# A change to a kernel

A Trainium2 kernel in Tile. Each change is traced through the code before it is run; then its result is given, and at the end why.

## The inputs

From the reference program:

~~~python
D_MODEL = 1024
BATCH = 1
SEQ = 512
DEPTH = 1
RET_HEADS = 8
RET_DK = 64
RET_DV = 128
DN_HEADS = 8
DN_DK = 128
DN_DV = 128
CHUNK = 128
SHORT_CONV = 4
FFN_CONV = 3
D_FF = 2816
ROPE_BASE = 10000.0
EPS = 1e-6
GN_EPS = 1e-5
RET_QK = RET_HEADS * RET_DK
RET_V = RET_HEADS * RET_DV
DN_QK = DN_HEADS * DN_DK
DN_V = DN_HEADS * DN_DV
SPLITS = (RET_QK, RET_QK, RET_V, RET_V, DN_QK, DN_QK, DN_V, DN_V, DN_HEADS, DN_HEADS, D_MODEL, D_MODEL)
D_IN = sum(SPLITS)
DN_CONV_CH = 2 * DN_QK + DN_V
kernel_name = "retention_gated_deltanet_convffn_hybrid"
_drawn_inputs = setup_inputs
def setup_inputs(seed: int = 0) -> dict:
    key = jax.random.key(seed)
    ks = jax.random.split(key, 20)
    f32 = jnp.float32
    nrm = lambda k, shape, s: jax.random.normal(k, shape, f32) * s
    dt = jnp.exp(jax.random.uniform(ks[6], (DEPTH, DN_HEADS), f32, np.log(1e-3), np.log(1e-1)))
    return {
        "x": jax.random.normal(ks[0], (BATCH, SEQ, D_MODEL), f32),
        "g_mix": 1.0 + nrm(ks[1], (DEPTH, D_MODEL), 0.05),
        "w_in": nrm(ks[2], (DEPTH, D_MODEL, D_IN), D_MODEL ** -0.5),
        "ret_norm_g": 1.0 + nrm(ks[3], (DEPTH, RET_V), 0.05),
        "dn_conv_w": nrm(ks[4], (DEPTH, SHORT_CONV, DN_CONV_CH), SHORT_CONV ** -0.5),
        "dn_a_log": jnp.log(jax.random.uniform(ks[5], (DEPTH, DN_HEADS), f32, 1.0, 16.0)),
        "dn_dt_bias": dt + jnp.log(-jnp.expm1(-dt)),
        "dn_norm_g": 1.0 + nrm(ks[7], (DEPTH, DN_DV), 0.05),
        "w_ret_br": nrm(ks[8], (DEPTH, RET_V, D_MODEL), RET_V ** -0.5),
        "w_dn_br": nrm(ks[9], (DEPTH, DN_V, D_MODEL), DN_V ** -0.5),
        "w_o": nrm(ks[10], (DEPTH, D_MODEL, D_MODEL), D_MODEL ** -0.5),
        "g_ffn": 1.0 + nrm(ks[11], (DEPTH, D_MODEL), 0.05),
        "w_up": nrm(ks[12], (DEPTH, D_MODEL, 2 * D_FF), D_MODEL ** -0.5),
        "ffn_conv_w": nrm(ks[13], (DEPTH, FFN_CONV, 2 * D_FF), FFN_CONV ** -0.5),
        "ffn_conv_b": nrm(ks[14], (DEPTH, 2 * D_FF), 0.01),
        "w_down": nrm(ks[15], (DEPTH, D_FF, D_MODEL), D_FF ** -0.5),
        "g_final": 1.0 + nrm(ks[16], (D_MODEL,), 0.05),
    }
def setup_inputs(seed=0):
    import zlib
    import numpy as np
    out = dict(_drawn_inputs(seed))
    spreads = {}
    factors = {'ret_norm_g': 3.634, 'dn_norm_g': 3.374, 'ffn_conv_b': 8.0}
    for name, (base, spread) in spreads.items():
        noise = np.random.default_rng([zlib.crc32(name.encode()), seed]).standard_normal(out[name].shape)
        drawn = base * np.exp(spread * noise) if base else spread * noise
        out[name] = __import__('jax').numpy.asarray(drawn.astype(out[name].dtype))
    for name, factor in factors.items():
        out[name] = (out[name] * factor).astype(out[name].dtype)
    return out
~~~

## The kernel

This version passes the check below. Parts that the changes do not touch are left out, as marked.

~~~python
import heapq
import math
from contextlib import ExitStack
import numpy as np
import concourse.bacc as bacc
import concourse.bass as bass
import concourse.tile as tile
from concourse import bass_utils, mybir
F32 = mybir.dt.float32
F32R = mybir.dt.float32r
AF = mybir.ActivationFunctionType
ALU = mybir.AluOpType
PSUM = bass.MemoryType.PSUM
DRAM = bass.MemoryType.DRAM
P = 128
T = 512
D = 1024
NT = T // P
KT = D // P
H = 8
RDK = 64
DFF = 2816
NF = DFF // P
EPS = 1e-6
GN_EPS = 1e-5
DK_SCALE = 128 ** -0.5
RQ, RK, RV, RG, DQ, DK_, DV_, DZ, DB, GR, GD = (
    0, 512, 1024, 2048, 3072, 4096, 5120, 6144, 7168, 7184, 8208)
# ... lines 29 to 38 stand in the diff
        for h in range(4 * g, 4 * g + 4):
            b += [("c", "w_in", o + h * P) for o in (DK_, DQ, DV_)]
        if g == 0:
            for o in (RQ, RK, RV, RV + 512):
# ... lines 43 to 60 stand in the diff
        self.clock = 0.0
        self.free = {}
        self.tasks = []
        self.n = 0
        self.now = None
        self.done = None
    def issue(self, engine, us):
        at = self.clock if self.now is None else self.now
        self.done = self.free[engine] = max(self.free.get(engine, 0.0), at) + us
    def product(self, us):
        self.clock += us
        self.done = self.clock
    def spawn(self, gen, after=0.0):
        self.n += 1
        heapq.heappush(self.tasks, ((self.clock if self.now is None else self.now) + after, self.n, gen))
    def poll(self):
        while self.tasks and self.tasks[0][0] <= self.clock:
            at, _, gen = heapq.heappop(self.tasks)
            self.now, self.done = at, None
            try:
                more = next(gen) or 0.0
                at = (at if self.done is None else self.done + self.HOP) + more
                self.n += 1
                heapq.heappush(self.tasks, (at, self.n, gen))
            except StopIteration:
                pass
            self.now = None
    def hold(self, cond):
        while not cond():
            self.clock = max(self.clock, self.tasks[0][0])
            self.poll()
# ... lines 92 to 94 left out
        self.order, self.name, self.engine, self.cost = order, name, engine, cost
# ... lines 96 to 109 left out
        self.order, self.engine = order, engine
    def matmul(self, out, lhsT, rhs, start, stop, **kw):
        m = max(lhsT.shape[-1], out.shape[-1])
        if lhsT.dtype == F32R:
            self.order.product(max(256, out.shape[-1]) / 2400)
        else:
            self.order.product(max(2 * m, 4 * out.shape[-1], 64) / 2400)
        self.engine.matmul(out, lhsT, rhs, start=start, stop=stop, **kw)
    def transpose(self, out, in_, identity):
        self.order.product(0.108)
        self.engine.transpose(out, in_, identity)
def body(nc, tc, ctx, io):
    sp = nc.sync
    order = Order()
    spawn, poll, hold = order.spawn, order.poll, order.hold
    vec = Engine(order, "vec", nc.vector, lambda n: 0.08 + 0.00104 * n)
# ... lines 126 to 129 left out
    heap = ctx.enter_context(tc.tile_pool(name="heap", bufs=1))
    wp = ctx.enter_context(tc.tile_pool(name="wp", bufs=1))
    mini = ctx.enter_context(tc.tile_pool(name="mini", bufs=1))
    psp = ctx.enter_context(tc.tile_pool(name="psp", bufs=8, space=PSUM))
    dram = ctx.enter_context(tc.tile_pool(name="dram", bufs=1, space=DRAM))
    mix = ExitStack()
    small = mix.enter_context(tc.tile_pool(name="small", bufs=1))
    late = []
    HEAP, HEAP2, RAWB, WB = 64, 17, 2, 4
    def S(name, dt=F32):
        return heap.tile([P, T], dt, name=name, tag="s", bufs=HEAP)
    def S2(name, dt=F32):
        return late[0].tile([P, T], dt, name=name, tag="s2", bufs=HEAP2)
    def s4(name, n=4, bufs=16):
        return mini.tile([P, n], F32, name=name, tag=f"n{n}", bufs=bufs)
    def PS(name):
        return psp.tile([P, T], F32, name=name, tag="ps")
    def v3(ap, n=4):
        return ap.rearrange("p (n f) -> p n f", n=n)
    def bc(ap, f=P):
        return ap.unsqueeze(2).to_broadcast([ap.shape[0], ap.shape[1], f])
    def ck(n, f=P):
# ... lines 152 to 182 stand in the diff
            return
# ... lines 184 to 190 stand in the diff
        yield
        lo = wp.tile([P, n], F32R, name="wlo", tag="wlo", bufs=WB)
# ... lines 193 to 198 stand in the diff
        count["take"] += 1
        assert BLOCKS[i][0] == kind
        hold(lambda: i in ready)
        hi, lo = ready.pop(i)
        n = 8 if kind == "c" else hi.shape[1] // 512
        return v3(hi, n), v3(lo, n)
    def used():
        spawn(weights(), 0.1)
    def mm3(ps, whi, wlo, xhi, xlo, start, stop):
        pe.matmul(ps, whi, xhi, start=start, stop=False)
        pe.matmul(ps, whi, xlo, start=False, stop=False)
        pe.matmul(ps, wlo, xhi, start=False, stop=stop)
    def dense_c(x, name):
        whi, wlo = take("c")
        ps = PS(name)
        for k in range(KT):
            mm3(ps, whi[:, k], wlo[:, k], x[0][k], x[1][k], k == 0, k == KT - 1)
            poll()
        used()
        return ps
    def dense_c_halves(x, names, ready_half, first=None):
        ws, pss = [], [PS(n) for n in names]
        for hf in range(2):
            c = ck(hf, 256)
            for i, ps in enumerate(pss):
                if hf == 0:
                    ws.append(take("c"))
                for k in range(KT):
                    hold(lambda: ready_half(hf, k))
                    if first and i == 0:
                        first(hf, k)
                    mm3(ps[:, c], ws[i][0][:, k], ws[i][1][:, k], x[0][k][:, c], x[1][k][:, c], k == 0, k == KT - 1)
                    poll()
                if hf:
                    used()
        return pss
    def dense_r(pss, x, k0=0, nb=4, last=KT, done=None, groups=(range(NT),), tail=1):
        blocks = {}
        parts = [ps if isinstance(ps, list) else [(slice(0, T), ps)] for ps in pss]
        def block(i, ts, part=None):
# ... lines 239 to 251 stand in the diff
                block(i, ts)
                if ts is groups[-1]:
                    used()
            for t in ts:
# ... lines 256 to 264 stand in the diff
    ident = cst[:, C_ID:C_ID + P]
    umask = cst[:, C_U:C_U + P]
    ones = const.tile([P, P], F32, name="ones")
    vec.memset(ones, 1.0)
    mhalf = const.tile([P, 4], F32, name="mhalf")
    vec.memset(mhalf, -0.5)
    def rsqrt(out, ms):
        pool.tensor_tensor(out, ms, mhalf[:, :out.shape[1]], ALU.pow)
    def load_rows(src, n, S=S):
        g = [S(f"{n}{i}") for i in range(2)]
        for i in range(2):
            sp.dma_start(g[i], src[ck(i, T)].partition_broadcast(P))
        return g
    def row_scale(ssq, out):
        r = s4("rs", 1)
        vec.scalar_tensor_tensor(r, ssq[:, :1], EPS, ssq[:, 1:], ALU.add, ALU.add)
        yield
        rsqrt(out, r)
    def half_ssq(ssq, i, half, junk):
        if i == 0:
            act.activation(junk, half, AF.Square, scale=1.0 / 32.0, accum_out=ssq[:, i:i + 1])
        else:
            vec.scalar_tensor_tensor(junk, half, 1.0 / 1024.0, half, ALU.mult, ALU.mult, accum_out=ssq[:, i:i + 1])
    def split(dst_hi, dst_lo, src, scale=None):
        if scale is None:
            act.copy(dst_hi, src)
            yield
            vec.tensor_tensor(dst_lo, src, dst_hi.bitcast(F32), ALU.subtract)
        else:
            act.activation(dst_hi, src, AF.Identity, scale=scale)
            yield
            vec.scalar_tensor_tensor(dst_lo, src, scale, dst_hi.bitcast(F32), ALU.mult, ALU.subtract)
    def transpose4(src, name):
        pt = PS(name)
        for n in range(NT):
            pe.transpose(pt[:, ck(n)], src[:, ck(n)], ident)
        return pt
    xv = io["x"].rearrange("(t p) d -> t p d", p=P)
    x_in = [[S(f"x{t}{i}") for i in range(2)] for t in range(NT)]
    alog = const.tile([P, H], F32, name="alog")
    dtb = const.tile([P, H], F32, name="dtb")
    for t in range(NT):
        for i in range(2):
            sp.dma_start(x_in[t][i], xv[t, :, ck(i, T)])
        if t == 0:
# ... lines 310 to 316 stand in the diff
    sp.dma_start(cst2, io["cst"][:, 256:])
    xs_all = [None] * NT
    warm = PS("warm")
    for _ in range(16):
        pe.matmul(warm[:, :P], ones, ones, start=True, stop=True)
    order.clock = 0.0
    def norm_in(t):
        xs = [S(f"xs{t}{i}") for i in range(2)]
        ssq = s4("ssqx", 2)
# ... lines 326 to 328 left out
        rr = s4("rr", 1)
        yield from row_scale(ssq, rr)
        yield
        vec.tensor_scalar(xs[0], x_in[t][0], rr, None, ALU.mult)
        if t < 2:
            act.activation(xs[1], x_in[t][1], AF.Identity, scale=rr)
        else:
            pool.tensor_scalar(xs[1], x_in[t][1], rr, None, ALU.mult)
        xs_all[t] = xs
    for t in range(NT):
        spawn(norm_in(t), (3.4, 4.9, 11.0, 12.6)[t])
    ba_hi = const.tile([P, 8 * 16], F32R, name="ba_hi")
    ba_lo = const.tile([P, 8 * 16], F32R, name="ba_lo")
    spawn(split(ba_hi, ba_lo, prm[:, P_BA:P_BA + P]), 5.5)
    ba_hi, ba_lo = v3(ba_hi, 8), v3(ba_lo, 8)
    for i in range(WB):
        spawn(weights(), (7.0, 13.0, 17.0, 21.0)[i])
    uhi = [S(f"uhi{k}", F32R) for k in range(KT)]
# ... lines 347 to 352 stand in the diff
    def u_half(hf):
        while not (xs_all[2 * hf] and xs_all[2 * hf + 1]):
            yield 0.1
        yield 0.5
        for k2 in range(KT // 2):
            pt = PS("pt")
            for kk in range(2):
                k = 2 * k2 + kk
                for t in range(2):
                    pe.transpose(pt[:, ck(2 * kk + t)], xs_all[2 * hf + t][k // 4][:, ck(k % 4)], ident)
            for kk in range(2):
                spawn(u_split(hf, 2 * k2 + kk, pt[:, ck(kk, 256)]), 0.1)
            yield -0.2
    for hf in range(2):
        spawn(u_half(hf), (4.0, 8.0)[hf])
# ... lines 368 to 448 left out
    def decay_tile(h):
# ... lines 450 to 454 left out
        act.activation(gb, gb, AF.Exp, scale=-1.0)
        yield
        em[h] = gb
    def conv_silu(ps, ci, name):
        w = prm[:, P_CW + 4 * ci:P_CW + 4 * ci + 4]
        acc = S(name)
        act.activation(acc, ps, AF.Identity, scale=w[:, 3:4])
        yield
        for j in (2, 1, 0):
            s = 3 - j
            vec.scalar_tensor_tensor(acc[:, s:], ps[:, :T - s], w[:, j:j + 1], acc[:, s:], ALU.mult, ALU.add)
# ... lines 466 to 470 left out
    NS = GH * NT
    NP = 4 * NS
    tts = [small.tile([P, NT, P], F32, name=f"tt{i}") for i in range(GH)]
    tas = [small.tile([P, NT, 64], F32, name=f"ta{i}") for i in range(2)]
    def clear():
        for tl in tts + tas:
# ... lines 477 to 482 stand in the diff
    heads = [dict(h=h, got=set()) for h in range(H)]
    def k_front(hd, ps):
        h = hd["h"]
        kT = hd["kT"] = yield from conv_silu(ps, 8 + h, f"k{h}")
        yield PW
        pkt = transpose4(kT, "pkt")
        pkk = PS("pkk")
# ... lines 490 to 492 left out
        A = hd["A"] = S(f"A{h}")
        ktok = hd["ktok"] = S(f"ktok{h}")
        ssk = s4("ssk")
        for n in range(NT):
            act.activation(A[:, ck(n)], pkt[:, ck(n)], AF.Square, accum_out=ssk[:, n:n + 1])
        while "G" not in have:
            yield 0.3
        for n in range(NT):
            act.activation(ktok[:, ck(n)], pkt[:, ck(n)], AF.Identity, scale=ekd[:, h, n:n + 1])
        yield -0.9
        vec.tensor_scalar(ssk, ssk, EPS, None, ALU.add)
        rk = s4("rk")
# ... lines 505 to 507 left out
        while h not in em:
# ... lines 509 to 593 left out
    def solve_up(hd, i):
        tt, ta, A = tts[i], tas[i % 2], v3(hd["A"])
# ... lines 596 to 636 left out
    doT = {}
    def scan(hd, i):
# ... lines 639 to 683 left out
        pt = transpose4(o, "pot")
        yield
        d = S(f"doT{h}")
        act.activation(d, pt, AF.Identity, scale=prm[:, P_DG:P_DG + 1])
        doT[h] = d
# ... lines 689 to 709 left out
    def rq_front(t, _, ps):
        x = rotary(ps, t, "qrot")
        yield PW
        pt = transpose4(x, "prqT")
# ... lines 714 to 717 left out
    def rk_front(t, _, ps):
        x = rotary(ps, t, f"krot{t}")
        yield PW
        pt = transpose4(x, "prkT")
# ... lines 722 to 725 left out
    def rv_front(c):
        def done(t, _, ps):
# ... lines 728 to 732 left out
    roT = {}
# ... lines 734 to 742 left out
        for sT, ps in zip(sTs, pss):
# ... lines 744 to 771 left out
        for e, po in enumerate(pos):
            spawn(ret_norm(2 * hp + e, po))
    def ret_norm(h, po):
# ... lines 775 to 780 left out
        rr, var = s4("rgn"), s4("rvar")
# ... lines 782 to 789 left out
        pt = transpose4(ro, "proT")
        yield
        d = S(f"roT{h}")
        act.activation(d, pt, AF.Identity, scale=prm[:, P_RG + h:P_RG + h + 1])
        roT[h] = d
    def ret_back():
        while any(a is None for a in (*rqT, *rkT, *(b for a in rv for b in a))):
            yield 0.3
        for hp in range(4):
            sTs = yield from ret_scores(hp)
            yield from ret_state(hp)
            spawn(ret_out(hp, sTs))
            yield 8.0
    pba = PS("pba")
    def ba_part(hf, k):
        c = ck(hf, 256)
        mm3(pba[:16, c], ba_hi[:, k], ba_lo[:, k], uhi[k][:, c], ulo[k][:, c], k == 0, k == KT - 1)
        if hf and k == KT - 1:
            spawn(decays(pba), 0.2)
    spawn(decay_tiles(range(GH)))
    def dn_front(g):
        for hd in heads[g * GH:(g + 1) * GH]:
            fronts = (k_front, q_front, v_front)
            names = ("pk", "pq", "pv")
            if hd["h"] == 0:
                pss = dense_c_halves(u, names[:2], lambda hf, k: (hf, k) in u_ready, ba_part)
                for f, ps in zip(fronts, pss):
                    spawn(f(hd, ps))
                fronts, names = fronts[2:], names[2:]
            for f, n in zip(fronts, names):
                spawn(f(hd, dense_c(u, n)))
        spawn(solve(g))
    dn_front(0)
# ... lines 823 to 873 stand in the diff
            sp.dma_start(h1[t][i], xv[t, :, ck(i, T)])
    u2hi = [S(f"u2hi{k}", F32R) for k in range(KT)]
    u2lo = [S(f"u2lo{k}", F32R) for k in range(KT)]
    ssqs = [s4("ssq1", 2) for _ in range(NT)]
    def o_done(i):
        def done(t, _, ps):
            vec.tensor_tensor(h1[t][i], ps, h1[t][i], ALU.add)
            yield
            junk = S("junk")
            half_ssq(ssqs[t], i, h1[t][i], junk)
            if i == 0:
                return
            yield
            rr = s4("rr", 1)
            yield from row_scale(ssqs[t], rr)
            yield
            for i2 in range(2):
                xs = S("hs")
                vec.tensor_scalar(xs, h1[t][i2], rr, None, ALU.mult)
                spawn(u2_out(t, i2, xs), 0.6 * (i2 + 1))
        return done
    u2_ready = set()
    def u2_out(t, k4, xs):
        pt = transpose4(xs, "pt")
        yield
        for kk in range(4):
            k = 4 * k4 + kk
            spawn(u2_split(t, k, pt[:, ck(kk)]))
    def u2_split(t, k, ps):
# ... lines 903 to 909 stand in the diff
        acc = S2("acc")
        act.activation(acc, ps, AF.Identity, scale=w[:, 2:3], bias=prm[:, P_FB + ci:P_FB + ci + 1])
        yield
        for j in (1, 0):
            s = 2 - j
# ... lines 915 to 943 stand in the diff
        gate[j] = a
        yield
    def ffn_b(j, ps):
        b = yield from ffn_conv(ps, NF + j)
        while j not in gate:
# ... lines 949 to 962 stand in the diff
    pss = dense_c_halves(u2, ("pa", "pb", "pa"), u2_half)
    spawn(ffn_a(0, pss[0]))
    spawn(ffn_b(0, pss[1]))
    spawn(ffn_a(1, pss[2]))
    spawn(ffn_b(1, dense_c(u2, "pb")))
    for j in range(2, NF):
        spawn(ffn_a(j, dense_c(u2, "pa")))
        spawn(ffn_b(j, dense_c(u2, "pb")))
    gfin = load_rows(io["g_final"], "gfin")
    ov = io["out"].rearrange("(t p) d -> t p d", p=P)
    ssqf = [s4("ssqf", 3) for _ in range(NT)]
    hg = {}
    sumf = [None] * NT
    at = [0]
    def operands():
        for p, (_, name) in enumerate(PRODUCTS):
            if name == "B11":
                continue
            while at[0] < p - 1:
                yield 0.5
            for k in range(NK):
                while (name, k) not in act_raw:
# ... lines 985 to 988 left out
    def into(t, i, ps, op, c=slice(0, T), last=False):
        hh, n = h1[t][i], i + (c.start > 0)
        vec.tensor_tensor(hh[:, c], hh[:, c], ps, op)
        yield
        if not last:
            return
        if (t, i) not in hg:
            hg[t, i] = S(f"hg{t}{i}")
        g = hg[t, i]
        junk = S("junk")
        act.activation(junk[:, c], hh[:, c], AF.Square, scale=1.0 / 32.0, accum_out=ssqf[t][:, n:n + 1])
        vec.tensor_tensor(g[:, c], hh[:, c], gfin[i][:, c], ALU.mult)
        yield
        sm = s4("sm", 1)
        if sumf[t] is None:
            vec.tensor_scalar(sm, ssqf[t][:, n:n + 1], EPS, None, ALU.add)
        else:
            vec.tensor_tensor(sm, sumf[t], ssqf[t][:, n:n + 1], ALU.add)
        sumf[t] = sm
        done[t] += c.stop - c.start
        if done[t] < D:
            return
        yield
        rr = s4("rr", 1)
        rsqrt(rr, sm)
        yield
        o = hg[t, 1 - i]
        act.activation(o, o, AF.Identity, scale=rr)
        vec.tensor_scalar(g, g, rr, None, ALU.mult)
# ... lines 1018 to 1079 stand in the diff
    idx = np.arange(P, dtype=f8)
    c = np.zeros((P, C_N), np.float32)
    c[:, C_ID:C_ID + P] = np.eye(P)
    c[:, C_U:C_U + P] = idx[:, None] <= idx[None, :]
    gamma = 1.0 - 2.0 ** (-5.0 - np.arange(H, dtype=f8))
    qd = gamma[:, None] ** (idx[None, :] + 1.0) * RDK ** -0.5
# ... lines 1086 to 1089 left out
    c[:, C_VD:C_VD + H] = gamma[None, :] ** -(idx[:, None] + 1.0)
    inv = (np.float32(10000.0) ** (-np.arange(0, RDK, 2, dtype=np.float32) / np.float32(RDK))).astype(np.float32)
    ang = (np.arange(T, dtype=np.float32)[:, None] * inv[None, :]).astype(f8)
    cos = np.concatenate([np.cos(ang)] * 2, 1).reshape(NT, P, RDK).transpose(1, 0, 2)
    sin = np.concatenate([-np.sin(ang), np.sin(ang)], 1).reshape(NT, P, RDK).transpose(1, 0, 2)
    c[:, C_RC:C_RC + 256] = cos.reshape(P, 256)
# ... lines 1096 to 1112 stand in the diff
    p[:, P_GF:P_GF + 8] = g_ffn.reshape(KT, P).T
    p[:, P_CW:P_CW + 96] = dn_conv_w.T.reshape(24, P, 4).transpose(1, 0, 2).reshape(P, 96)
    p[:, P_RG:P_RG + 8] = ret_norm_g.reshape(8, P).T
    p[:, P_DG] = dn_norm_g
    p[:, P_FW:P_FW + 132] = ffn_conv_w.T.reshape(44, P, 3).transpose(1, 0, 2).reshape(P, 132)
    p[:, P_FB:P_FB + 44] = ffn_conv_b.reshape(44, P).T
    p[:, P_BA:P_BA + P] = w_in[:, DB:DB + 16].reshape(KT, P, 16).transpose(1, 0, 2).reshape(P, P)
    return p
def kernel(**inputs):
    a = {k: np.asarray(v) for k, v in inputs.items()}
    ws = {k: a[k][0] for k in ("w_in", "w_dn_br", "w_ret_br", "w_o", "w_up", "w_down")}
# ... lines 1124 to 1130 stand in the diff
        "g_final": np.ascontiguousarray(a["g_final"]),
        "dn_a_log": np.ascontiguousarray(a["dn_a_log"][0]),
        "dn_dt_bias": np.ascontiguousarray(a["dn_dt_bias"][0]),
    }
    nc = bacc.Bacc("TRN2", target_bir_lowering=False, num_devices=1, dynamic_dma_scratch_size=1024)
    io = {k: nc.dram_tensor(k, v.shape, F32, kind="ExternalInput").ap() for k, v in arrays.items()}
    io["out"] = nc.dram_tensor("out", (T, D), F32, kind="ExternalOutput").ap()
    with tile.TileContext(nc) as tc:
        with ExitStack() as ctx:
            et = mybir.EngineType
            ctx.enter_context(tc.manual_schedule(engines={et.PE, et.Activation, et.DVE, et.Pool}))
            body(nc, tc, ctx, io)
    r = bass_utils.run_bass_kernel_spmd(nc, [arrays], core_ids=[0])
    return r.results[0]["out"].reshape(1, T, D)
~~~

## The check

Each version is built for the chip and then run in the instruction-level simulator with its race detector on. The run must end, and the outputs must be finite and agree with the reference within bounds. A version can fail by a data race, a semaphore race, a deadlock, NaN or inf, wrong values, a read of memory that it has not written, or a refusal by the build. The simulator fills memory that was never written with NaN and refuses most reads of bytes that still belong to an earlier tile. Tile gives a tile its slot at its first write; tiles of one tag take their slots in the order in which the code first writes them, while other ready work may be reordered; a deadlock over slots is found when the kernel is built.

## Change 1, to the kernel above

~~~diff
--- before.py
+++ after.py
@@ -29,10 +29,15 @@
 P_CW, P_RG, P_DG, P_FW, P_FB, P_BA, P_GM, P_GF, P_N = 0, 96, 104, 105, 237, 281, 409, 417, 425
 C_ID, C_U, C_QD, C_VD, C_GC, C_RC, C_RS, C_N = 0, 128, 256, 768, 776, 780, 1036, 1292
 NK = NF // 2
-KW = NK * 512
+HK = KT // 2
+DOWN = 4
+INNER = (HK, HK, HK, HK, NK)
 PRODUCTS = (("w11", "B11"), ("w12", "B21"), ("s2", "T2"), ("s1", "T1"), ("s3", "T3"), ("s4", "B22"), ("w22", "T4"))
 WD = {"w11": 0, "w12": 1, "w21": 2, "w22": 3}
-SUMS = (("s1", "w21", "w22"), ("s2", "w11", "s1"), ("s4", "w12", "s2"), ("s3", "w11", "w21"))
+SUMS = (("s1", "w21", "w22"), ("s3", "w11", "w21"), ("s2", "w11", "s1"), ("s4", "w12", "s2"))
+def quarter_blocks(s):
+    n = INNER[s]
+    return [("q", s, name, i, min(2, n - 2 * i)) for name, _ in PRODUCTS for i in range((n + 1) // 2)]
 def weight_blocks():
     b = []
     for g in range(2):
@@ -43,18 +48,16 @@
                 b += [("r", "w_in", 2 * i, o) for i in range(4)]
     b += [("c", "w_in", RG + c * P) for c in range(8)]
     b += [("c", "w_in", DZ + c * P) for c in range(8)]
-    for c in range(8):
-        b += [("c", "w_in", GD + c * P), ("c", "w_in", GR + c * P),
-              ("c", "w_dn_br", c * P), ("c", "w_ret_br", c * P)]
+    for s in range(DOWN):
+        b += quarter_blocks(s)
     for o in (0, 512):
         b += [("r", "w_o", 2 * i, o) for i in range(4)]
     for j in range(NF):
         b += [("c", "w_up", j * P), ("c", "w_up", DFF + j * P)]
-    for name, _ in PRODUCTS:
-        b += [("d", name, i, min(2, NK - 2 * i)) for i in range((NK + 1) // 2)]
+    b += quarter_blocks(DOWN)
     return b
 BLOCKS = weight_blocks()
-NB = sum(b[0] != "d" for b in BLOCKS)
+PLAIN = [b for b in BLOCKS if b[0] != "q"]
 class Order:
     HOP = 0.3
     def __init__(self):
@@ -152,31 +155,39 @@
         return slice(n * f, (n + 1) * f)
     PW = 0.6
     raws, ready = {}, {}
-    count = dict(fetch=0, split=0, take=0)
+    count = dict(fetch=0, split=0, take=0, plain=0)
+    free = {"wraw": RAWB, "wraw2": 0}
     def fetch():
-        i = count["fetch"]
-        if i < len(BLOCKS):
+        while count["fetch"] < len(BLOCKS) and any(free.values()):
+            tag = "wraw" if free["wraw"] else "wraw2"
+            free[tag] -= 1
+            i = count["fetch"]
+            count["fetch"] += 1
             b = BLOCKS[i]
-            if b[0] == "d":
-                n, own = 512 * b[3], (i - NB) % 4 < 2
-                raws[i] = (wp if own else late[0]).tile([P, n], F32, name="wraw" if own else "wraw2",
-                                                        tag="wraw" if own else "wraw2", bufs=RAWB)
-                sp.dma_start(raws[i], quarter(b[1])[:, 1024 * b[2]:1024 * b[2] + n])
+            n = 512 * b[4] if b[0] == "q" else D
+            raw = (wp if tag == "wraw" else late[0]).tile([P, n], F32, name=tag, tag=tag, bufs=RAWB)
+            if b[0] == "q":
+                sp.dma_start(raw, quarter(b[1], b[2])[:, 1024 * b[3]:1024 * b[3] + n])
             else:
-                raws[i] = wp.tile([P, D], F32, name="wraw", tag="wraw", bufs=RAWB)
-                sp.dma_start(raws[i], io["w"][i])
-            count["fetch"] += 1
-    sums = {n: dram.tile([P, KW], F32, name=n) for n, _, _ in SUMS}
-    def quarter(name):
-        return io["wd"][WD[name]] if name in WD else sums[name]
-    def presum():
-        for n, a, b in SUMS:
-            for i in range(4):
-                c = ck(i, KW // 4)
-                nc.gpsimd.dma_start(sums[n][:, c], quarter(a)[:, c])
-                yield 6.0
-                nc.gpsimd.dma_start(sums[n][:, c], quarter(b)[:, c], accum_op=ALU.add)
-                yield 8.0
+                sp.dma_start(raw, io["w"][count["plain"]])
+                count["plain"] += 1
+            raws[i] = raw, tag
+    sums = {(s, n): dram.tile([P, 512 * INNER[s]], F32, name=f"{n}_{s}") for s in range(5) for n, _, _ in SUMS}
+    def quarter(s, name):
+        if name not in WD:
+            return sums[s, name]
+        return (io["wd"] if s == DOWN else io["wm"][s])[WD[name]]
+    def presum(s, parts, gap):
+        n = 512 * INNER[s] // parts
+        for add in range(2):
+            for name, a, b in SUMS:
+                for i in range(parts):
+                    c = ck(i, n)
+                    if add:
+                        nc.gpsimd.dma_start(sums[s, name][:, c], quarter(s, b)[:, c], accum_op=ALU.add)
+                    else:
+                        nc.gpsimd.dma_start(sums[s, name][:, c], quarter(s, a)[:, c])
+                    yield gap
     def weights():
         i = count["split"]
         if i == len(BLOCKS):
@@ -184,7 +195,7 @@
         count["split"] += 1
         while i not in raws:
             yield 0.3
-        raw = raws.pop(i)
+        raw, tag = raws.pop(i)
         n = raw.shape[1]
         hi = wp.tile([P, n], F32R, name="whi", tag="whi", bufs=WB)
         act.copy(hi, raw)
@@ -193,6 +204,7 @@
         vec.tensor_tensor(lo, raw, hi.bitcast(F32), ALU.subtract)
         ready[i] = (hi, lo)
         yield
+        free[tag] += 1
         fetch()
     def take(kind):
         i = count["take"]
@@ -239,13 +251,12 @@
             if i not in blocks:
                 blocks[i] = take("r")
             whi, wlo = blocks[i]
-            hold(lambda: x[1][k0 + 2 * i + 1] is not None)
+            hold(lambda: all(x(k0 + 2 * i + kk, t) for t in ts for kk in range(2)))
             for t in ts:
                 for kk in range(2):
                     k = k0 + 2 * i + kk
                     for c, ps in parts[t] if part is None else (part,):
-                        mm3(ps, x[0][k][:, ck(t)], x[1][k][:, ck(t)], whi[:, kk, c], wlo[:, kk, c],
-                            k == 0, k == last - 1)
+                        mm3(ps, *x(k, t), whi[:, kk, c], wlo[:, kk, c], k == 0, k == last - 1)
                         poll()
         for ts in groups:
             for i in range(nb - tail):
@@ -256,9 +267,49 @@
                 for n, part in enumerate(parts[t]):
                     for i in range(nb - tail, nb):
                         block(i, (t,), part)
-                        if t == NT - 1 and n == len(parts[t]) - 1:
+                        if ts is groups[-1] and t == ts[-1] and n == len(parts[t]) - 1:
                             used()
                     spawn(done(t, *part))
+    def product(p, opnd, nk, accs, tail=0):
+        name = PRODUCTS[p][1]
+        nb = (nk + 1) // 2
+        blocks = {}
+        def block(i, t, c, ps, first):
+            if i not in blocks:
+                blocks[i] = take("q")
+            whi, wlo = blocks[i]
+            for kk in range(whi.shape[1]):
+                k = 2 * i + kk
+                hold(lambda: (name, k) in opnd)
+                xhi, xlo = (a[:, ck(t)] for a in opnd[name, k])
+                s0, s1 = first and k == 0, k == nk - 1
+                pe.matmul(ps, xhi, whi[:, kk, c], start=s0, stop=False, skip_group_check=True)
+                pe.matmul(ps, xlo, whi[:, kk, c], start=False, stop=False, skip_group_check=True)
+                pe.matmul(ps, xhi, wlo[:, kk, c], start=False, stop=s1, skip_group_check=True)
+                poll()
+        for i in range(nb - tail):
+            for t in range(2):
+                for c, ps, first, _ in accs[t]:
+                    block(i, t, c, ps, first)
+            used()
+        for t in range(2):
+            for n, (c, ps, first, then) in enumerate(accs[t]):
+                for i in range(nb - tail, nb):
+                    block(i, t, c, ps, first)
+                    if t == 1 and n == len(accs[1]) - 1:
+                        used()
+                spawn(then, 0.1 if tail else 0.1 + 0.7 * t)
+    def halves(a):
+        return a[:, ck(0, 256)], a[:, ck(1, 256)]
+    def combine(raw, k, nk, y, z):
+        b11, b12 = halves(raw[k])
+        b21, b22 = halves(raw[k + nk])
+        (t3, t1), (t2, t4) = halves(y), halves(z)
+        vec.tensor_tensor(t3, b22, b12, ALU.subtract)
+        vec.scalar_tensor_tensor(t2, t3, -1.0, b11, ALU.mult, ALU.subtract)
+        vec.tensor_tensor(t1, b11, b12, ALU.subtract)
+        vec.scalar_tensor_tensor(t4, t2, -1.0, b21, ALU.mult, ALU.subtract)
+    full = slice(0, T)
     cst = const.tile([P, 256], F32, name="cst")
     cst2 = small.tile([P, C_N - 256], F32, name="cst2")
     prm = const.tile([P, P_N], F32, name="prm")
@@ -310,7 +361,9 @@
             sp.dma_start(cst, io["cst"][:, :256])
         if t == 1:
             sp.dma_start(prm, io["prm"])
+            free["wraw"] = 1
             fetch()
+    free["wraw"] = 1
     fetch()
     sp.dma_start(alog, io["dn_a_log"].partition_broadcast(P))
     sp.dma_start(dtb, io["dn_dt_bias"].partition_broadcast(P))
@@ -347,6 +400,8 @@
     ulo = [S(f"ulo{k}", F32R) for k in range(KT)]
     u = (uhi, ulo)
     u_ready = set()
+    def u_tile(k, t):
+        return uhi[k][:, ck(t)], ulo[k][:, ck(t)]
     def u_split(hf, k, pt):
         yield from split(uhi[k][:, ck(hf, 256)], ulo[k][:, ck(hf, 256)], pt, prm[:, P_GM + k:P_GM + k + 1])
         u_ready.add((hf, k))
@@ -477,6 +532,10 @@
             pool.memset(tl, 0.0)
             yield 3.0
     spawn(clear(), 30.0)
+    def presums():
+        for s in range(DOWN):
+            yield from presum(s, 1, 9.5)
+    spawn(presums(), 40.0)
     a_dram = [dram.tile([4, GH, NT, 32, 32], F32, name=f"a_dram{g}") for g in range(2)]
     x_dram = [dram.tile([4, GH, NT, 32, 32], F32, name=f"x_dram{g}") for g in range(2)]
     R32 = [ck(b, 32) for b in range(4)]
@@ -823,51 +882,140 @@
     for front in (rq_front, rk_front, rv_front(0), rv_front(1)):
         if front is rk_front:
             spawn(decay_tiles(range(GH, H)), 65.0)
-        dense_r([PS("pr") for _ in range(NT)], u, done=front)
+        dense_r([PS("pr") for _ in range(NT)], u_tile, done=front)
     spawn(ret_back())
     dn_front(1)
-    dd, rr_ = ([None] * 8, [None] * 8), ([None] * 8, [None] * 8)
-    def gate_out(ps, c, src, x, name):
-        sz = S("sz")
+    dd, rr_, uu = ({} for _ in range(3))
+    u_opnd, d_opnd, r_opnd = ({} for _ in range(3))
+    sums_of = {}
+    def combine_c(raw, x, c):
+        y, z = S(f"{x}y{c}"), S(f"{x}z{c}")
+        combine(raw, c, HK, y, z)
+        sums_of[x, c] = y, z
+    def gate_out(ps, c, src, raw, x):
+        sz = S(f"{x}{c}")
         act.activation(sz, ps, AF.Silu)
         while c not in src:
             yield 0.3
         yield
         vec.tensor_tensor(sz, sz, src.pop(c), ALU.mult)
-        hi, lo = S(f"{name}h{c}", F32R), S(f"{name}l{c}", F32R)
-        yield
-        yield from split(hi, lo, sz)
-        x[0][c], x[1][c] = hi, lo
-    for src, x, name in ((roT, rr_, "rr"), (doT, dd, "dd")):
+        raw[c] = sz
+        yield
+    def u_raw():
+        for k in (0, 4, 1, 5, 2, 6, 3, 7):
+            uu[k] = S(f"ur{k}")
+            pool.tensor_tensor(uu[k], uhi[k].bitcast(F32), ulo[k].bitcast(F32), ALU.add)
+            yield 3.0
+            if k >= HK:
+                combine_c(uu, "u", k - HK)
+                yield 1.0
+    for k in range(HK):
+        for i, (j, t) in (("B11", (0, 0)), ("B21", (1, 0)), ("B22", (1, 1))):
+            u_opnd[i, k] = tuple(a[k + HK * j][:, ck(t, 256)] for a in u)
+    def parts_of(opnd, names, src):
+        hi, lo = S("oh", F32R), S("ol", F32R)
+        yield from split(hi, lo, src)
+        for (name, k), h, l in zip(names, halves(hi), halves(lo)):
+            opnd[name, k] = h, l
+    def part_of(opnd, name, k, src):
+        hi, lo = halves(S("o", F32R))
+        yield from split(hi, lo, src)
+        opnd[name, k] = hi, lo
+    def operands_c(opnd, raw, x, gap):
+        for c in range(HK) if raw else ():
+            while c not in raw:
+                yield 0.3
+            spawn(part_of(opnd, "B11", c, raw[c][:, ck(0, 256)]))
+            yield gap
+        for c in range(HK) if raw else ():
+            while c + HK not in raw:
+                yield 0.3
+            spawn(parts_of(opnd, (("B21", c), ("B22", c)), raw[c + HK]))
+            combine_c(raw, x, c)
+            yield gap
+        for c in range(HK):
+            while (x, c) not in sums_of:
+                yield 0.3
+            spawn(parts_of(opnd, (("T2", c), ("T4", c)), sums_of[x, c][1]))
+            yield gap
+        for c in range(HK):
+            spawn(parts_of(opnd, (("T3", c), ("T1", c)), sums_of[x, c][0]))
+            yield gap
+    for src, raw, x in ((roT, rr_, "r"), (doT, dd, "d")):
+        if x == "d":
+            spawn(u_raw(), 8.0)
         for c in range(8):
-            spawn(gate_out(dense_c(u, "pz"), c, src, x, name))
+            spawn(gate_out(dense_c(u, "pz"), c, src, raw, x))
     hold(lambda: not order.tasks)
     mix.close()
     late.append(ctx.enter_context(tc.tile_pool(name="heap2", bufs=1, reuse_waits="tile")))
-    m = ([None] * 8, [None] * 8)
-    def merge(c, sgs, pys):
-        for sg, py in zip(sgs, pys):
-            vec.tensor_tensor(sg, sg, py, ALU.mult)
-        vec.tensor_tensor(sgs[0], sgs[0], sgs[1], ALU.add)
-        hi, lo = S2(f"mh{c}", F32R), S2(f"ml{c}", F32R)
-        yield
-        yield from split(hi, lo, sgs[0])
-        m[0][c], m[1][c] = hi, lo
-    def sigmoid(sg, ps):
-        act.activation(sg, ps, AF.Sigmoid)
-        yield
-    for c in range(8):
-        sgs, pys = [], []
-        for _ in range(2):
-            ps = dense_c(u, "pgate")
-            sg = S2("sg")
-            spawn(sigmoid(sg, ps))
-            sgs.append(sg)
-        for x in (dd, rr_):
-            pys.append(dense_c(x, "py"))
-        spawn(merge(c, sgs, pys))
-    hold(lambda: not order.tasks)
-    spawn(presum())
+    free["wraw2"] = RAWB
+    fetch()
+    def all_operands():
+        yield from operands_c(u_opnd, None, "u", 1.2)
+        yield from operands_c(d_opnd, dd, "d", 3.0)
+        yield from operands_c(r_opnd, rr_, "r", 3.0)
+    spawn(all_operands())
+    mh, ml = {}, {}
+    gates = [{}, {}]
+    merged = {}
+    def m_tile(k, t):
+        i = k // HK
+        if (t, i) not in ml:
+            return None
+        return mh[t, i][:, ck(k % HK)], ml[t, i][:, ck(k % HK)]
+    def m_out(t, i, r):
+        yield 0.2
+        pt = transpose4(r, "pmt")
+        yield
+        hi, lo = S2(f"mh{t}{i}", F32R), S2(f"ml{t}{i}", F32R)
+        yield from split(hi, lo, pt)
+        mh[t, i], ml[t, i] = hi, lo
+    def gate_end(s, t, i, r, ps):
+        if ps is None:
+            act.activation(r, r, AF.Sigmoid)
+        else:
+            act.activation(r, ps, AF.Sigmoid, scale=-1.0)
+        gates[s][t, i] = r
+        yield
+    def branch_end(s, t, i, r, ps):
+        g = gates[s - 2].pop((t, i))
+        if ps is None:
+            vec.tensor_tensor(r, r, g, ALU.mult)
+        else:
+            vec.scalar_tensor_tensor(r, ps, -1.0, g, ALU.mult, ALU.mult)
+        if s == 2:
+            merged[t, i] = r
+            return
+        vec.tensor_tensor(r, r, merged.pop((t, i)), ALU.add)
+        yield
+        yield from m_out(t, i, r)
+    def matrix(s, opnd):
+        res = {}
+        end = branch_end if s >= 2 else gate_end
+        def copied(t, i, ps, sign=1.0):
+            r = res[t, i] = (S if s < 2 else S2)(f"res{s}")
+            act.activation(r, ps, AF.Identity, scale=sign)
+            yield
+        def ended(t, i, ps, op):
+            r = res.pop((t, i))
+            vec.tensor_tensor(r, r, ps, op)
+            yield
+            yield from end(s, t, i, r, None)
+        def only(t, i, ps):
+            yield from end(s, t, i, (S if s < 2 else S2)(f"res{s}"), ps)
+        A, C = ([PS("py") for _ in range(2)] for _ in range(2))
+        product(0, opnd, HK, [[(full, A[t], True, copied(t, 0, A[t]))] for t in range(2)])
+        product(1, opnd, HK, [[(full, C[t], True, ended(t, 0, C[t], ALU.add))] for t in range(2)])
+        product(2, opnd, HK, [[(full, A[t], False, copied(2 + t, 0, A[t]))] for t in range(2)])
+        E = [PS("py") for _ in range(2)]
+        product(3, opnd, HK, [[(full, E[t], True, copied(2 + t, 1, E[t], -1.0))] for t in range(2)])
+        product(4, opnd, HK, [[(full, A[t], False, ended(2 + t, 1, A[t], ALU.subtract))] for t in range(2)])
+        product(5, opnd, HK, [[(full, E[t], False, ended(2 + t, 0, E[t], ALU.add))] for t in range(2)])
+        product(6, opnd, HK, [[(full, A[t], False, only(t, 1, A[t]))] for t in range(2)], tail=1)
+    for s, opnd in enumerate((u_opnd, u_opnd, d_opnd, r_opnd)):
+        matrix(s, opnd)
+    spawn(presum(DOWN, 4, 7.0))
     h1 = [[S(f"h1_{t}{i}") for i in range(2)] for t in range(NT)]
     for t in range(NT):
         for i in range(2):
@@ -903,7 +1051,7 @@
         yield from split(u2hi[k][:, ck(t)], u2lo[k][:, ck(t)], ps, prm[:, P_GF + k:P_GF + k + 1])
         u2_ready.add((t, k))
     for i in range(2):
-        dense_r([PS("po") for _ in range(NT)], m, done=o_done(i), groups=((0, 1), (2, 3)) if i else (range(NT),))
+        dense_r([PS("po") for _ in range(NT)], m_tile, done=o_done(i), groups=((0, 1), (2, 3)) if i else ((2, 3), (0, 1)))
     u2 = (u2hi, u2lo)
     def ffn_conv(ps, ci):
         w = prm[:, P_FW + 3 * ci:P_FW + 3 * ci + 3]
@@ -915,29 +1063,20 @@
             vec.scalar_tensor_tensor(acc[:, s:], ps[:, :T - s], w[:, j:j + 1], acc[:, s:], ALU.mult, ALU.add)
         yield
         return acc
-    act_raw, parts = {}, {}
+    f_raw, act_raw, parts = {}, {}, {}
     gate = {}
-    def pair(name, S=S):
-        t = S(name)
-        return t[:, ck(0, 256)], t[:, ck(1, 256)]
     def operand(name, k, src):
         x = S(f"{name}{k}", F32R)
         hi, lo = x[:, ck(0, 256)], x[:, ck(1, 256)]
         yield from split(hi, lo, src)
         parts[name, k] = hi, lo
-    def combine(k):
-        b11, b12 = act_raw["B11", k], act_raw["B12", k]
-        b21, b22 = act_raw["B21", k], act_raw["B22", k]
-        t3, t1 = pair(f"y{k}")
-        t2, t4 = pair(f"z{k}", S2 if k < 9 else S)
-        vec.tensor_tensor(t3, b22, b12, ALU.subtract)
-        vec.scalar_tensor_tensor(t2, t3, -1.0, b11, ALU.mult, ALU.subtract)
-        vec.tensor_tensor(t1, b11, b12, ALU.subtract)
-        vec.scalar_tensor_tensor(t4, t2, -1.0, b21, ALU.mult, ALU.subtract)
-        for n, t in (("T1", t1), ("T2", t2), ("T3", t3), ("T4", t4)):
-            act_raw[n, k] = t
-        for n in ("B11", "B12"):
-            del act_raw[n, k]
+    def combine_f(k):
+        y, z = S(f"y{k}"), (S2 if k < 9 else S)(f"z{k}")
+        combine(f_raw, k, NK, y, z)
+        act_raw["T3", k], act_raw["T1", k] = halves(y)
+        act_raw["T2", k], act_raw["T4", k] = halves(z)
+        act_raw["B21", k], act_raw["B22", k] = halves(f_raw.pop(k + NK))
+        del f_raw[k]
     def ffn_a(j, ps):
         a = yield from ffn_conv(ps, j)
         act.activation(a, a, AF.Silu)
@@ -949,14 +1088,12 @@
             yield 0.3
         r = S(f"r{j}")
         vec.tensor_tensor(r, gate.pop(j), b, ALU.mult)
-        i, k = divmod(j, NK)
-        for t in range(2):
-            act_raw[f"B{i + 1}{t + 1}", k] = r[:, ck(t, 256)]
-        yield
-        if i == 0:
-            yield from operand("B11", k, act_raw["B11", k])
+        f_raw[j] = r
+        yield
+        if j < NK:
+            yield from operand("B11", j, r[:, ck(0, 256)])
         else:
-            combine(k)
+            combine_f(j - NK)
             yield
     def u2_half(hf, k):
         return (2 * hf, k) in u2_ready and (2 * hf + 1, k) in u2_ready
@@ -1018,62 +1155,25 @@
         for k in (1 - i, i):
             sp.dma_start(ov[t, :, ck(k, T)], hg[t, k])
     done = [0] * NT
-    def down(p, accs, start, tail=None):
-        name = PRODUCTS[p][1]
+    def down(p, accs, tail=0):
         at[0] = p
-        nb = (NK + 1) // 2
-        blocks = {}
-        def block(i, t, c, ps, first):
-            if i not in blocks:
-                blocks[i] = take("d")
-            whi, wlo = blocks[i]
-            for kk in range(whi.shape[1]):
-                k = 2 * i + kk
-                hold(lambda: (name, k) in parts)
-                xhi, xlo = (a[:, ck(t)] for a in parts[name, k])
-                s0, s1 = first and k == 0, k == NK - 1
-                pe.matmul(ps, xhi, whi[:, kk, c], start=s0, stop=False, skip_group_check=True)
-                pe.matmul(ps, xlo, whi[:, kk, c], start=False, stop=False, skip_group_check=True)
-                pe.matmul(ps, xhi, wlo[:, kk, c], start=False, stop=s1, skip_group_check=True)
-                poll()
-        lead = nb - (tail or 0)
-        for i in range(lead):
-            for t in range(2):
-                for c, ps, first, _ in accs[t]:
-                    block(i, t, c, ps, first)
-            used()
-        if tail:
-            for t in range(2):
-                for n, (c, ps, first, then) in enumerate(accs[t]):
-                    for i in range(lead, nb):
-                        block(i, t, c, ps, first)
-                        if t == 1 and n == len(accs[1]) - 1:
-                            used()
-                    spawn(then)
-        else:
-            for t in range(2):
-                for _, _, _, then in accs[t]:
-                    if then is not None:
-                        spawn(then, 0.1 + 0.7 * t)
-    full = slice(0, T)
-    for _ in range(2):
-        fetch()
+        product(p, parts, NK, accs, tail)
     A, C, E = ([PS("pd") for _ in range(2)] for _ in range(3))
-    down(0, [[(full, A[t], True, into(t, 0, A[t], ALU.add))] for t in range(2)], True)
-    down(1, [[(full, C[t], True, into(t, 0, C[t], ALU.add, last=True))] for t in range(2)], True)
-    down(2, [[(full, A[t], False, into(2 + t, 0, A[t], ALU.add))] for t in range(2)], False)
-    down(3, [[(full, E[t], True, into(2 + t, 1, E[t], ALU.subtract))] for t in range(2)], True)
+    down(0, [[(full, A[t], True, into(t, 0, A[t], ALU.add))] for t in range(2)])
+    down(1, [[(full, C[t], True, into(t, 0, C[t], ALU.add, last=True))] for t in range(2)])
+    down(2, [[(full, A[t], False, into(2 + t, 0, A[t], ALU.add))] for t in range(2)])
+    down(3, [[(full, E[t], True, into(2 + t, 1, E[t], ALU.subtract))] for t in range(2)])
     def fifth(t):
         yield from into(2 + t, 1, A[t], ALU.subtract, last=True)
         if t == 1:
             yield from into(1, 1, A[1], ALU.subtract)
-    down(4, [[(full, A[t], False, fifth(t))] for t in range(2)], False)
-    down(5, [[(full, E[t], False, into(2 + t, 0, E[t], ALU.add, last=True))] for t in range(2)], False)
+    down(4, [[(full, A[t], False, fifth(t))] for t in range(2)])
+    down(5, [[(full, E[t], False, into(2 + t, 0, E[t], ALU.add, last=True))] for t in range(2)])
     F = [PS("pd") for _ in range(2)]
-    halves = [ck(n, 256) for n in range(2)]
+    cs = [ck(n, 256) for n in range(2)]
     down(6, [[(full, A[0], False, into(0, 1, A[0], ALU.subtract, last=True))],
-             [(c, f[:, :256], True, into(1, 1, f[:, :256], ALU.subtract, c, last=True)) for c, f in zip(halves, F)]],
-         False, tail=4)
+             [(c, f[:, :256], True, into(1, 1, f[:, :256], ALU.subtract, c, last=True)) for c, f in zip(cs, F)]],
+         tail=4)
     hold(lambda: not order.tasks)
 def constants():
     f8 = np.float64
@@ -1096,17 +1196,18 @@
     c[:, C_RS:C_RS + 256] = sin.reshape(P, 256)
     return c
 def pack_weights(ws):
-    w = np.empty((NB, P, D), np.float32)
-    for i, b in enumerate(BLOCKS[:NB]):
+    w = np.empty((len(PLAIN), P, D), np.float32)
+    for i, b in enumerate(PLAIN):
         if b[0] == "c":
             m = ws[b[1]][:, b[2]:b[2] + P].reshape(KT, P, P)
         else:
             m = ws[b[1]][b[2] * P:(b[2] + 2) * P, b[3]:b[3] + 512].reshape(2, P, 512)
         w[i] = m.transpose(1, 0, 2).reshape(P, D)
     return w
-def pack_down(w):
-    q = w.reshape(2, NK, P, 2, 512).transpose(3, 0, 2, 1, 4)
-    return np.ascontiguousarray(q.reshape(4, P, KW))
+def pack_quarters(w):
+    n = w.shape[0] // P // 2
+    q = w.reshape(2, n, P, 2, 512).transpose(3, 0, 2, 1, 4)
+    return np.ascontiguousarray(q.reshape(4, P, n * 512))
 def pack_params(g_mix, g_ffn, dn_conv_w, ret_norm_g, dn_norm_g, ffn_conv_w, ffn_conv_b, w_in):
     p = np.empty((P, P_N), np.float32)
     p[:, P_GM:P_GM + 8] = g_mix.reshape(KT, P).T
@@ -1124,7 +1225,9 @@
     arrays = {
         "x": np.ascontiguousarray(a["x"][0]),
         "w": pack_weights(ws),
-        "wd": pack_down(ws["w_down"]),
+        "wm": np.stack([pack_quarters(m) for m in (ws["w_in"][:, GD:GD + D], ws["w_in"][:, GR:GR + D],
+                                                   ws["w_dn_br"], ws["w_ret_br"])]),
+        "wd": pack_quarters(ws["w_down"]),
         "prm": pack_params(a["g_mix"][0], a["g_ffn"][0], a["dn_conv_w"][0], a["ret_norm_g"][0], a["dn_norm_g"][0],
                            a["ffn_conv_w"][0], a["ffn_conv_b"][0], ws["w_in"]),
         "cst": constants(),
~~~

### Trace

1. The diff, hunk by hunk.
 - `INNER`, `SUMS` and `quarter_blocks`: the merge matrices become seven-product block products with inner size `HK` = 4.
 - `BLOCKS`: the gate and branch "c" blocks become "q" blocks.
 - `fetch`, `free` and `weights`: raw slots of tags `wraw` and `wraw2` are counted.
 - `sums`, `quarter`, `presum`: DRAM tiles for five matrices, written by gpsimd DMAs.
 - `dense_r`: operands come through a function, and `used()` moves.
 - `product`, `halves`, `combine`: shared code, `product` taken from `down`.
 - Startup fetches; `u_tile`; `presums` from 40 us on.
 - Middle: `gate_out`, `u_raw`, `operands_c`, `matrix`, `m_out`, all in tag "s" (64 slots), "s2" (17) or PSUM tag "ps" (8).
 - FFN tail: `combine_f`, `down` over `product`. Host: `pack_quarters`, `wm`.

2. Algebra. With s2 = w11+w21+w22 and T2 = B12-B22-B11, A after products 0, 2, 4 is -w21·B11 + w22·(B12-B22-B11). Then `copied(2 + t, 1, E[t], -1.0)` minus A gives w21·B12 + w22·B22, which is right. Product 5 yields w11·B12 + w12·B22. Product 6 negated yields w21·B11 + w22·B21, matching `scale=-1.0` in `gate_end` and -1.0 in `branch_end`. The values hold.

3. Are sums emitted before they are fetched? `SUMS` order s1, s3, s2, s4 in the add pass makes s1 complete before s2 adds it, and s2 before s4. For s=0 the adds run at 78 to 116 us. Fetch of `s2` for s=0 falls six blocks ahead, near the end of the gate products (over 280 us). `hold(lambda: not order.tasks)` then drains `presums`. For DOWN, the s2 adds end at 28·7 = 196 us; two `dense_r` (about 41 us) and 44 dense blocks (about 225 us) come first. Closed.

4. Raw slots: `free["wraw"] = 1` then `fetch()`, twice, gives two loads; later each split does `free[tag] += 1`. After `late`, two `wraw2` loads follow. At most four blocks are split and outstanding, matching `WB` = 4, also in `dense_r` with groups ((2,3),(0,1)), since `used()` runs only in the last group. Closed.

5. PSUM: is A overwritten before it is copied? `copied` is spawned 0.1 or 0.8 us after product 0, and product 1 lasts 24 matmuls × 0.213 = 5.1 us before product 2 touches A. The same holds for E around product 4. A DRAM accumulate of 2048 elements per row equals the 2048 that the Trainium skill (DMA page) gives for CCE. Closed on the printed lines.

6. Operand writers: `m_tile` returns `None` until both halves exist, and `dense_r` holds on that. `u_opnd` B11, B21, B22 are views of `uhi`, `ulo`. Closed.

7. Do the tiles of tag "s" fit in `HEAP` = 64? At the start of the matrices (time 0) live tiles are: `uhi` and `ulo` 16, u sums y and z 8, `d` raws 8, `r` raws 8, total 40. Each matrix lasts 7 × 5.1 = 35.8 us, so s=1 runs from 35.8 to 71.7.

8. `all_operands` is paced by its gaps. The u part (gap 1.2, eight steps, to 9.6 us) adds 16 operand tiles and frees 8 sums: 48. So u holds 32, raws 16. The d part (gap 3.0) adds one tile per c for B11, at 9.6 to 18.6 us: d holds 12. Then each of four steps adds `oh`, `ol`, `y`, `z` and frees two raws. `combine_c` issues four vector operations, so a step is about 3.0 + 0.3 + 1.4 = 4.7 us: 21.6, 26.3, 31.0, 35.7. After these d holds 4 + 8 + 8 = 20.

9. The result tiles for s < 2 also come from `S`: `(S if s < 2 else S2)(f"res{s}")`. Two appear at 5.1, two at 15.4, two at 20.5, two at 35.8; s=1 adds two at 41, 51, 56, 71.7. All stay live in `gates` until s=2.

10. What frees u tiles? Both gate matrices use `u_opnd`, so nothing of u goes before s=1. Its product 0 ends at about 41 us and frees the eight B11 tiles: u holds 24. The next to go are the T3/T1 tiles, after product 4 of s=1, near 61 us; B21/B22 tiles go after product 5, T2/T4 after product 6.

11. Count between 41 and 61 us. The T2/T4 loop of d runs at about 40.4, 43.4, 46.4, 49.4, each adding two tiles and freeing one z. After two trips: u 24, r raws 8, d 22, results 10, total 64. The third trip, at about 46 us, asks for a 65th tile. At 51 us two results come, giving about 68; at 58 us, with d at 26 and results 14, about 72. A slower vector queue shifts the d steps by a few microseconds, which still lies before 61. Earlier, near 31 to 41 us, the count by these figures also goes above 64.

12. Can a slot come free all the same? `parts_of` starts with `act.copy(dst_hi, src)`, so the scalar engine stands at that write. All 64 holders have readers emitted later. The first to finish would be T3/T1, read by product 4 of s=1. Product 4 accumulates on A, which must first be read by `copied(2 + t, 0, A[t])`, a scalar instruction emitted later on the same engine (about 51 us), itself writing a tile of the same tag. Product 4's weight blocks also need a later `act.copy(hi, raw)`. The engines are under `manual_schedule`, so scalar order is the emission order. The remaining holders include gates and d operands, read only in s=2, and r raws and d's sums `y` and `z`, read by later scalar and vector instructions. The wait closes on itself.

13. Remaining places: S2 use (s=2 and s=3 results, `merged`, `mh`, `ml`) peaks near 17 and is not needed for the finding. `down` keeps `at[0] = p` and hands `parts` to `product`; its form matches the replaced code.

14. Weighing: values, sums order and PSUM turnover hold. The tag "s" demand exceeds 64 from about 46 us of the matrices, with no release that does not sit behind the blocked scalar engine. The schedule is fixed by the emission clock, so this shows on every run, and it would be found at build as a slot deadlock. The remaining doubt is the exact pacing of left-out cost lines, which could shift the count by a few tiles.

Verdict before the run: it deadlocks (chance of passing: 27 in 100).

### Result

The version deadlocked.

~~~text
DeadlockException: Deadlock detected!
Tile ol_5131 (needed by I-5141, InstTensorTensor from kernel.py::109) is waiting for a slot of tag 's' of pool 'heap' (bufs=64); all of that tag's slots are held by dy0_4904, dy1_4951, dy2_4996, dy3_5056, dz1_4952, dz2_4997, dz3_5057, o_4793, o_4820, o_4851, o_4879, oh_4699, oh_4706, oh_4716, oh_4728, oh_4739, oh_4758, oh_4769, oh_4783, oh_4910, oh_4957, oh_5002, oh_5062, oh_5103, oh_5130, ol_4700, ol_4707, ol_4717, ol_4729, ol_4740, ol_4759, ol_4770, ol_4784, ol_4911, ol_4958, ol_5003, ol_5063, ol_5104, r0_3621, r1_3665, r2_3709, r3_3752, r4_3795, r5_3837, r6_3882, r7_3943, res0_4748, res0_47 [cut]
Tile wraw_5176 (needed by I-5177, InstDMACopy from kernel.py::170) is waiting for a slot of tag 'wraw' (without tag= or offset=, a tile's tag is its name) of pool 'wp' (bufs=2); all of that tag's slots are held by wraw_5087, wraw_5148.
Tile wraw2_5202 (needed by I-5203, InstDMACopy from kernel.py::170) is waiting for a slot of tag 'wraw2' (without tag= or offset=, a tile's tag is its name) of pool 'heap2' (bufs=2); all of that tag's slots are held by wraw2_5101, wraw2_5125.
If the tiles on a line above must be live at the same time, raise bufs= for their tag or give some of them another tag.
  line 1241, in kernel: with tile.TileContext(nc) as tc:
~~~

## Trying a fix

Steps 11 and 12 found this. The holder list, cut inside `res0_47`, holds `dz1_4952` but no `dz0`, so tag `s` fills one trip earlier: `ol_5131` belongs to the second T2/T4 trip. A repair must park results outside `s` and pace the sums.

~~~diff
--- before.py
+++ after.py
@@ -939,4 +939,6 @@
             spawn(parts_of(opnd, (("T2", c), ("T4", c)), sums_of[x, c][1]))
             yield gap
+        while x == "d" and len(gates[1]) < 4:
+            yield 0.3
         for c in range(HK):
             spawn(parts_of(opnd, (("T3", c), ("T1", c)), sums_of[x, c][0]))
@@ -995,5 +997,5 @@
         end = branch_end if s >= 2 else gate_end
         def copied(t, i, ps, sign=1.0):
-            r = res[t, i] = (S if s < 2 else S2)(f"res{s}")
+            r = res[t, i] = (S if s == 1 else S2)(f"res{s}")
             act.activation(r, ps, AF.Identity, scale=sign)
             yield
@@ -1004,5 +1006,5 @@
             yield from end(s, t, i, r, None)
         def only(t, i, ps):
-            yield from end(s, t, i, (S if s < 2 else S2)(f"res{s}"), ps)
+            yield from end(s, t, i, (S if s == 1 else S2)(f"res{s}"), ps)
         A, C = ([PS("py") for _ in range(2)] for _ in range(2))
         product(0, opnd, HK, [[(full, A[t], True, copied(t, 0, A[t]))] for t in range(2)])
~~~

Eight `res0` tiles move to `s2`, whose count reaches about 12 of 17 in s=2 and 16 in s=3. Before product 4 of s=1, tag `s` then holds at most about 24 u, 8 r raws, 25 d and 6 `res1`, so 63. The wait starts the T3/T1 trips only after that product releases eight u tiles. The margin of one, and values or races not reached before, remain the risk. Chance of passing: 77 in 100.

The patched version passed the check.

The run confirms that tag "s" no longer blocks the build, and the outputs agree; the patched version was not run on a chip. The patch cures the fault: eight results leave "s", and d's T3/T1 operands wait for product 4 of s=1, which gives up their overlap with earlier products. Neither change was tested alone. The try's "must" is too strong: by the message, more `bufs` for the tag is another way, where SBUF has room for them. The r operands are still paced by `yield gap`, behind d, so their count rests on timing.

## Why change 1 failed

A tile's slot is taken at its first write and freed by its last use; when every such use stands behind the blocked write, nothing can move. This follows from Tile's slot rule and the fixed engine order. Here the vector engine stands at the subtract that first writes `ol_5131`. The later `vec.tensor_tensor(lo, raw, ...)` of the weight blocks stands behind it, so product 4 of s=1, which would free the next eight u tiles, never gets its weights. Before the change the gate matrices had no result tiles in "s": each `sg` came from `S2` and was used up by its own `merge(c, sgs, pys)`, and the branch operands were complete before the loop.

On a chip. The build stops while the instructions are being ordered, so no program exists and nothing reaches a chip.

The trace in hindsight. The forecast was right and the cause reached: steps 9 to 11, counting "s" against 64, decided it.

Step 11 is false in "The third trip, at about 46 us, asks for a 65th tile": the second trip does, at its second tile (24 + 8 + 22 + 10 = 64 with its first). Step 12 is false in "so the scalar engine stands at that write": the message names InstTensorTensor, the vector subtract of `split`; the scalar copy before it already had its slot. Step 14 repeats both errors, in "from about 46 us" and "the blocked scalar engine". Steps 9 and 12 also let all gates end in s=2, but `gates[s - 2]` reads those of s=1 in s=3.

The times of the d steps in steps 8 and 11 rest in part on left-out cost lines; the product times follow from the printed `matmul`. The result settles step 14's doubt about pacing. The trace named no second fault, and the patched version showed none.

To carry over. When operands for a later product are prepared by a timer from a fixed-size tag, count the tag's live tiles at each stage, mid-step before the old tile is freed. Then check that at least one holder can be released without any instruction that stands behind the write asking for the next slot.
